# A change to a kernel

A Trainium2 kernel in Tile. Each change is traced through the code before it is run; then its result is given, and at the end why.

## The inputs

From the reference program:

~~~python
D_MODEL = 1024
BATCH = 1
SEQ = 512
DEPTH = 2
CHUNK = 64
Q_BLOCK = 128
N_MIXERS = 2
SB_HEADS = 16
SB_HEAD_DIM = D_MODEL // SB_HEADS
DIFF_HEADS = 8
DIFF_HEAD_DIM = D_MODEL // (2 * DIFF_HEADS)
DIFF_V_DIM = 2 * DIFF_HEAD_DIM
ROPE_THETA = 500000.0
ROT_DIM = DIFF_HEAD_DIM // 4
D_FF = -(-8 * D_MODEL // (3 * 256)) * 256
EPS = 1e-6
NEG_INF = -1e30
N_SB = (DEPTH + 1) // 2
N_DIFF = DEPTH // 2
DEPTH_2 = 1
NORM_EPS = 1e-6
POOL_WINDOWS = (2, 4, 8, 16)
POOL_GROUPS = 4
POOL_WIDTH = D_MODEL // 2
POOL_GROUP_DIM = POOL_WIDTH // POOL_GROUPS
ATTN_HEADS = 8
ATTN_HEAD_DIM = 64
ATTN_WIDTH = ATTN_HEADS * ATTN_HEAD_DIM
SSD_HEAD_DIM = 64
SSD_WIDTH = D_MODEL
SSD_HEADS = SSD_WIDTH // SSD_HEAD_DIM
SSD_GROUPS = 2
SSD_STATE = 128
SSD_CONV = 4
SSD_CHUNK = 128
SSD_CONV_CH = SSD_WIDTH + 2 * SSD_GROUPS * SSD_STATE
N_BRANCH = 3
FFN_DIM = 2816
FFN_CONV = 3
IN_TOTAL = sum(IN_SPLITS)
_drawn_inputs = setup_inputs
def setup_inputs(seed=0):
    out = dict(first_inputs(seed))
    for name, value in second_inputs(seed + 1).items():
        if name != "x":
            out[name + "_2"] = value
    return out
def setup_inputs(seed=0):
    import zlib
    import numpy as np
    out = dict(_drawn_inputs(seed))
    spreads = {}
    factors = {'q_norm': 4.804,
     'k_norm': 4.826,
     'lambda_k1': 175.104,
     'lambda_q2': 6.997,
     'lambda_k2': 8.0,
     'sub_norm': 4.884,
     'norm_mix_2': 4.574,
     'ssd_conv_b_2': 6.147,
     'ssd_norm_2': 23.5,
     'norm_ffn_2': 6.045,
     'ffn_conv_b_2': 6.19,
     'norm_final_2': 25.535,
     'lambda_q1': 64.0,
     'ssd_d_2': 64.0,
     'pool_scale_2': 2.715}
    for name, (base, spread) in spreads.items():
        noise = np.random.default_rng([zlib.crc32(name.encode()), seed]).standard_normal(out[name].shape)
        drawn = base * np.exp(spread * noise) if base else spread * noise
        out[name] = jnp.asarray(drawn.astype(out[name].dtype))
    for name, factor in factors.items():
        out[name] = (out[name] * factor).astype(out[name].dtype)
    return out
~~~

## The kernel

This version passes the check below. Parts that the changes do not touch are left out, as marked.

~~~python
import math
from contextlib import ExitStack
import numpy as np
import concourse.bass as bass
import concourse.tile as tile
from concourse import mybir
F32 = mybir.dt.float32
F32R = mybir.dt.float32r
BF16 = mybir.dt.bfloat16
I32 = mybir.dt.int32
AF = mybir.ActivationFunctionType
ALU = mybir.AluOpType
AX = mybir.AxisListType
PSUM = bass.MemoryType.PSUM
P = 128
S = 512
D = 1024
NK = D // P
NT = S // P
FF = 2816
NF = FF // P
HF = NF // 2
EPS = 1e-6
# ... lines 24 to 30 stand in the diff
    row, col = i[:, None], i[None, :]
    c[:, C_ID:C_ID + P] = np.eye(P)
    c[:, C_TRI:C_TRI + P] = row <= col
    for h in range(24):
        for part in range(3):
            c[32 * part + h, C_SEL + h] = 1.0
    for g in range(4):
        w = 2 << g
        c[:, C_CNT + 16 * g:C_CNT + 16 * g + 16] = 1.0 / np.minimum(np.arange(16) + 1, w)
    c[:, C_INVF:C_INVF + 8] = np.array(
        [1.0, 0.1939227432012558, 0.03760603070259094, 0.007292664609849453, 0.0014142135623842478,
# ... lines 42 to 55 stand in the diff
    a = _off
    _off += n
    return a
V_AN0, V_FN0, V_AN1, V_FN1 = _cols(8), _cols(8), _cols(8), _cols(8)
V_NM, V_NF, V_NL = _cols(8), _cols(8), _cols(8)
V_PS, V_CW, V_CB, V_SN, V_SD = _cols(4), _cols(48), _cols(12), _cols(8), _cols(8)
# ... lines 62 to 66 left out
def vec_table(a):
    v = np.zeros((P, V_W), np.float32)
    def put(c, x):
        x = np.asarray(x).reshape(-1, P)
# ... lines 71 to 77 left out
    put(V_CB, a["ssd_conv_b_2"][0]); put(V_SN, a["ssd_norm_2"][0])
    put(V_SD, np.repeat(a["ssd_d_2"][0], 64))
# ... lines 80 to 83 left out
    for c, n in ((V_GQ, "q_norm"), (V_GK, "k_norm")):
        g = np.array(a[n][0])
        g[:16] = 1.0
        put(c, np.concatenate([g, g]))
    for i, n in enumerate(("lambda_q1", "lambda_q2", "lambda_k1", "lambda_k2")):
# ... lines 89 to 97 left out
def pack(w):
    K, N = w.shape
    return np.ascontiguousarray(
        w.reshape(K // P, P, N // P, P).transpose(2, 1, 0, 3)).reshape(N // P, P, K)
def packm(w):
    K, N = w.shape
    return np.ascontiguousarray(
        w.reshape(2, 4, P, N // 256, 256).transpose(3, 0, 2, 1, 4)).reshape(N // 256 * 2, P, 1024)
def packd(w):
    return np.ascontiguousarray(
        w.reshape(2, HF, P, NK, P).transpose(0, 3, 2, 1, 4)).reshape(2 * NK, P, HF * P)
def ilv(a, b):
    return np.ascontiguousarray(np.stack([a, b], 1)).reshape(-1, *a.shape[1:])
def layout(a):
    o = {}
    o["xT"] = np.ascontiguousarray(a["x"][0].T)
    o["pos"] = np.ascontiguousarray(a["positions"][0].reshape(NT, P).T)
    o["cst"] = const_table()
    o["msk"] = mask_table()
# ... lines 117 to 125 left out
    c = np.cumsum([0, 512, 512, 512, 512, 8, 1024, 1536, 16, 3072])
# ... lines 127 to 130 left out
    fd = np.zeros((D, P), np.float32)
# ... lines 132 to 137 left out
    o["b_pm"] = np.ascontiguousarray(a["pool_mix_2"][0].transpose(1, 0, 2)).reshape(P, 512)
# ... lines 139 to 146 left out
L1_ORDER = "p0 s0 s1 m0 p1 s2 m1 s3 o0 m2 p2 s4 o1 m3 s5 o2 m4 p3 s6 o3 m5 s7 o4 m6 o5 m7 o6 o7"
class Net:
    def __init__(self, ctx, tc, d, out):
        self.tc, self.nc, self.d, self.out = tc, tc.nc, d, out
        self.n = 0
        self.tabs, self.lam = None, None
        e = ctx.enter_context
        self.cp = e(tc.tile_pool(name="cp", bufs=1))
        self.wp = e(tc.tile_pool(name="wp", bufs=3))
        self.hp = e(tc.tile_pool(name="hp", bufs=1))
        self.tp = e(tc.tile_pool(name="tp", bufs=2))
        self.pp = e(tc.tile_pool(name="pp", bufs=1, space=PSUM))
    def nm(self, s):
        self.n += 1
        return f"{s}_{self.n}"
    def tl(self, pool, shape, dt, tag, bufs):
        return pool.tile(shape, dt, tag=tag, bufs=bufs, name=self.nm(tag))
    def ps(self, tag="mm"):
        return self.pp.tile([P, 512], F32, tag=tag, bufs={"mm": 2, "a": 2, "b": 2, "c": 1, "o": 1}[tag], name=self.nm(tag))
    def tmp(self, tag="tmp", bufs=4, shape=(P, 512), dt=F32):
        return self.tl(self.tp, list(shape), dt, tag, bufs)
    def v(self, c):
        return self.vec[:, c:c + 1]
    def split(self, hi, lo, src, gain=None):
        nc = self.nc
        if gain is None:
            nc.scalar.copy(hi, src)
            nc.vector.tensor_tensor(lo, src, hi.bitcast(F32), ALU.subtract)
        else:
            nc.scalar.activation(hi, src, AF.Copy, scale=gain)
            nc.vector.scalar_tensor_tensor(lo, src, gain, hi.bitcast(F32), ALU.mult, ALU.subtract)
    def fetch_w(self, ap, F):
        raw = self.wp.tile([P, F], F32, tag="raw", bufs=3, name=self.nm("raw"))
        self.nc.sync.dma_start(raw, ap)
        return raw
    def load_w(self, ap, F):
        raw = self.early.pop(0) if self.early else self.fetch_w(ap, F)
        hi = self.wp.tile([P, F], F32R, tag="whi", bufs=3, name=self.nm("whi"))
        lo = self.wp.tile([P, F], F32R, tag="wlo", bufs=3, name=self.nm("wlo"))
        self.split(hi, lo, raw)
        return hi, lo
    def mm3(self, ps, w, rhs, ks, first=True, last=True):
        hi, lo = w
        for n, (j, k) in enumerate(ks):
            rh, rl = rhs(k)
            c = slice(j * P, j * P + P)
            f, z = first and n == 0, last and n == len(ks) - 1
            self.nc.tensor.matmul(ps, hi[:, c], rh, start=f, stop=False)
            self.nc.tensor.matmul(ps, hi[:, c], rl, start=False, stop=False)
            self.nc.tensor.matmul(ps, lo[:, c], rh, start=False, stop=z)
    def h(self, k):
        return self.hh[k], self.hl[k]
    def proj(self, ap, rhs=None, nk=NK, tag="mm"):
        ps = self.ps(tag)
        w = self.load_w(ap, nk * P)
        self.mm3(ps, w, rhs or self.h, [(j, j) for j in range(nk)])
# ... lines 203 to 210 left out
    def proj_tok(self, ap, c, evac, tag="mm"):
        w = [self.load_w(ap[2 * c + i], 1024) for i in range(2)]
        for tp in range(2):
            ps = self.ps(tag)
            for t in (2 * tp, 2 * tp + 1):
                o = ps[:, (t % 2) * 256:(t % 2) * 256 + 256]
                tk = slice(t * P, t * P + P)
                for k in range(NK):
                    hi, lo = w[k // 4]
                    wc = slice((k % 4) * 256, (k % 4) * 256 + 256)
                    hh, hl = self.hh[k][:, tk], self.hl[k][:, tk]
                    self.nc.tensor.matmul(o, hh, hi[:, wc], start=t % 2 == 0 and k == 0, stop=False)
                    self.nc.tensor.matmul(o, hh, lo[:, wc], start=False, stop=False)
# ... lines 224 to 226 left out
    def rsqrt(self, out, m, t, ln=False):
        nc = self.nc
        if ln:
            nc.scalar.activation(t, m, AF.Ln)
            nc.scalar.activation(out, t, AF.Exp, scale=-0.5)
# ... lines 232 to 235 left out
        nc.vector.tensor_scalar(t, t, -0.5, 1.5, ALU.mult, ALU.add)
        nc.vector.tensor_tensor(out, out, t, ALU.mult)
    def setup(self, early):
# ... lines 239 to 243 left out
        for k in range(NK):
            t = self.tl(self.hp, [P, S], F32, "x", NK)
            nc.sync.dma_start(t, self.d["xT"][k * P:(k + 1) * P, :])
            self.x.append(t)
            if k in (1, 4) and early:
                self.early.append(self.fetch_w(self.d[early][len(self.early)], 1024))
# ... lines 250 to 257 stand in the diff
        warm = self.tmp("sq", 2, (P, 512), BF16)
        nc.gpsimd.memset(warm, 0.0)
        ps = self.ps("o")
        for i in range(12):
            nc.tensor.matmul(ps, warm[:, :P], warm, start=i == 0, stop=i == 11)
    def norm(self, g, tok=False, first=False, ln=False):
        nc = self.nc
        self.hh, self.hl = [], []
        acc = self.tmp("acc", 1)
        def square(k):
            if k == 0:
                nc.scalar.activation(acc, self.x[0], AF.Square)
            else:
                sq = self.tmp("sq", 2)
                nc.scalar.activation(sq, self.x[k], AF.Square)
                (nc.vector if first else nc.gpsimd).tensor_tensor(acc, acc, sq, ALU.add)
        for k in range(NK):
            hh = self.tl(self.hp, [P, S], F32R, "hh", NK)
            hl = self.tl(self.hp, [P, S], F32R, "hl", NK)
            self.split(hh, hl, self.x[k], self.v(g + k))
            self.hh.append(hh)
            self.hl.append(hl)
            if not first:
                square(k)
        if first:
# ... lines 283 to 290 left out
    def rms_tok(self, accs, ln=False):
        nc = self.nc
        ps = self.ps("o")
        todo = [(c, a) for a in accs for c in range(NT)]
        for n, (c, a) in enumerate(todo):
# ... lines 296 to 298 left out
        nc.vector.tensor_scalar(m, ps.rearrange("p (c k) -> p c k", k=P)[:, :, 0], 1.0 / D, EPS, ALU.mult, ALU.add)
# ... lines 300 to 302 left out
        for c in range(NT):
            k = slice(c * P, c * P + P)
# ... lines 305 to 309 left out
    def rms_row(self, acc, n):
        nc = self.nc
        ps = self.ps("o")
        nc.tensor.matmul(ps, self.ones, acc, start=True, stop=True)
        m, t, r = self.tmp("sq", 2), self.tmp("sq", 2), self.tmp("rB", 2)
        nc.vector.tensor_scalar(m, ps, 1.0 / n, EPS, ALU.mult, ALU.add)
        self.rsqrt(r, m, t)
        return r
    def add_x(self, k, ps):
        self.nc.vector.tensor_tensor(self.x[k], self.x[k], ps, ALU.add)
# ... lines 320 to 322 left out
    LO, HI = slice(0, 64), slice(64, 128)
    def stack_q(self, lp, src, gain=None, tag="qk", bufs=10):
        out = []
        for a, b in ((self.LO, self.HI), (self.HI, self.LO)):
            q = self.tl(lp, [P, S], F32R, tag, bufs)
            g = None if gain is None else gain[a]
            self.split(q[a], q[b], src[a], g)
            out.append(q)
        return out
    def stack_k(self, lp, src, gain=None, tag="qk", bufs=10):
        nc = self.nc
        lo = self.tl(lp, [P, S], F32R, tag, bufs)
        out = []
        for a, b in ((self.LO, self.HI), (self.HI, self.LO)):
            k = self.tl(lp, [P, S], F32R, tag, bufs)
            g = None if gain is None else gain[a]
            self.split(k[a], lo[a], src[a], g)
# ... lines 340 to 371 stand in the diff
                    ps = self.proj(self.d["l0_qk"][2 * p + i], tag="a" if p == 1 else "mm")
                    t = self.tl(lp, [P, S], F32, "qt", 2)
                    nc.vector.tensor_tensor(t, ps, self.rB, ALU.mult)
                    qk.append(f(lp, t, bufs=12))
                if p % 2 == 0:
                    v = self.tl(lp, [P, NT, 256], F32, "v", 2)
                    self.proj_tok(self.d["l0_v"], p // 2, lambda t, ps: nc.scalar.activation(
                        v[:, t, :], ps, AF.Copy, scale=self.rT[:, t:t + 1]), tag="b" if p == 0 else "mm")
                ws = []
                for hh in range(2):
                    w = {}
# ... lines 383 to 403 stand in the diff
                oh.append(h_)
                ol.append(l_)
            self.out_proj("l0_o", lambda k: (oh[k], ol[k]))
            self.lam_pair()
    def pv_T(self, lp, ws, v, c):
        nc = self.nc
        o = self.ps("o")
        for n, st in enumerate((((0, 0, 0),), ((1, 1, 0),), ((2, 2, 0), (3, 3, 256)))):
            wT = []
            N = st[-1][2] + (NT - st[-1][1]) * P
            for u in range(2):
                ps = self.ps("b")
                for kt, i0, off in st:
                    for i in range(i0, NT):
                        nc.tensor.transpose(ps[:, off + (i - i0) * P:off + (i - i0 + 1) * P],
                                            ws[u][i][:, kt * P:kt * P + P], self.id)
                t = self.tl(lp, [P, S], F32, "wT", 4)
                if n == 0:
                    nc.vector.tensor_copy(t[:, :N], ps[:, :N])
                else:
                    nc.scalar.copy(t[:, :N], ps[:, :N])
                wT.append(t)
            for kt, i0, off in st:
                for u in range(2):
                    nc.tensor.matmul(o[64 * u:64 * u + 64, i0 * P:], v[:, kt, c + 64 * u:c + 64 * u + 64],
                                     wT[u][:, off:off + (NT - i0) * P], start=kt == 0, stop=kt == NT - 1)
        return o
    def reduce_turns(self, r, k, step):
# ... lines 432 to 434 left out
        nc.vector.tensor_scalar(k, k, magic, None, ALU.add)
        nc.vector.tensor_scalar(k, k, -magic, None, ALU.add)
        for c in (6.28125, 0.001934051513671875, 1.2556658e-06):
            nc.vector.scalar_tensor_tensor(r, k, -c * step, r, ALU.mult, ALU.add)
    def rope_tables(self):
        nc, lp = self.nc, self.rt
        if self.tabs:
            return
        def t(name, shape=(P, NT, 8), dt=F32):
            return lp.tile(list(shape), dt, name="rt_" + name)
# ... lines 445 to 447 left out
        r, k, sn, cs = t("r"), t("k"), t("sn"), t("cs")
        nc.vector.tensor_tensor(r, posf[:, :, None].to_broadcast([P, NT, 8]),
                                self.cst[:, None, C_INVF:C_INVF + 8].to_broadcast([P, NT, 8]), ALU.mult)
# ... lines 451 to 455 left out
        nc.vector.tensor_scalar(k, k, -1.0, math.pi / 2, ALU.mult, ALU.add)
        nc.scalar.activation(cs, k, AF.Sin)
        tabs = []
        for i in range(2):
            g = [self.vec[:, None, V_ROT + 16 * i + 8 * j:V_ROT + 16 * i + 8 * j + 8].to_broadcast([P, NT, 8])
                 for j in range(2)]
            row = []
            for n, (f, gg) in enumerate(((cs, g[0]), (sn, g[1]), (cs, g[1]), (sn, g[0]))):
                o = t(f"{i}{n}")
                nc.vector.tensor_tensor(o, f, gg, ALU.mult)
                row.append(o)
            tabs.append(row)
# ... lines 468 to 474 left out
    def lam_pair(self):
        nc, lp = self.nc, self.cp
        if self.lam is not None:
            return
        pr, t, lam = (lp.tile([P, 2], F32, name=n) for n in ("lpr", "lt", "lam"))
        nc.vector.tensor_tensor(pr, self.vec[:, V_LAM:V_LAM + 2], self.vec[:, V_LAM + 2:V_LAM + 4], ALU.mult)
        ps = self.ps("c")
        nc.tensor.matmul(ps[:, 0:2], self.ones, pr, start=True, stop=True)
        nc.vector.tensor_copy(pr, ps[:, 0:2])
        self.exp_small(lam, pr, t)
        nc.vector.tensor_tensor(lam[:, 1:2], lam[:, 1:2], lam[:, 0:1], ALU.subtract)
        nc.vector.tensor_scalar(lam[:, 1:2], lam[:, 1:2], -LAM_INIT, None, ALU.add)
        nc.vector.memset(lam[:, 0:1], 1.0)
        self.lam = lam
    def diff_qk(self, lp, name, c, tab):
        nc = self.nc
        raw = self.tl(lp, [P, NT, 256], F32, "raw", 2)
        self.proj_tok(self.d[name], c, lambda t, ps: nc.scalar.activation(
            raw[:, t, :], ps, AF.Copy, scale=self.rT[:, t:t + 1]))
        ss, m, t_ = (self.tl(lp, [P, 16], F32, n, 2) for n in ("ss", "ssm", "sst"))
        rs = self.tl(lp, [P, 16], F32, "rs", 4)
        for i in range(2):
            sq = self.tmp("sq", 2)
            nc.scalar.activation(sq, raw[:, 2 * i:2 * i + 2, :].rearrange("p t d -> p (t d)"), AF.Square)
            nc.vector.tensor_reduce(ss[:, 8 * i:8 * i + 8], sq.rearrange("p (u d) -> p u d", d=64), AX.X, ALU.add)
        nc.vector.tensor_scalar(m, ss, 1.0 / 64, EPS, ALU.mult, ALU.add)
        self.rsqrt(rs, m, t_, True)
        qv = raw.rearrange("p t (u d) -> p t u d", d=64)
        x1, x2 = qv[:, :, :, 0:8], qv[:, :, :, 8:16]
        pr = []
        for x, f in ((x1, tab[0]), (x2, tab[1]), (x2, tab[2]), (x1, tab[3])):
            o = self.tl(lp, [P, NT, 4, 8], F32, "rp", 5)
            nc.gpsimd.tensor_tensor(o, x, f[:, :, None, :].to_broadcast([P, NT, 4, 8]), ALU.mult)
            pr.append(o)
        nc.gpsimd.tensor_tensor(x1, pr[0], pr[1], ALU.subtract)
        nc.gpsimd.tensor_tensor(x2, pr[2], pr[3], ALU.add)
        if name == "l1_k":
            f = raw.rearrange("p t (u d) -> p (t u) d", d=64)
            nc.vector.tensor_tensor(f, f, rs[:, :, None].to_broadcast([P, 16, 64]), ALU.mult)
        return raw, rs
    def diff_stack(self, lp, f, raw, hh, gain):
        ps = self.ps("c")
        for t in range(NT):
            self.nc.tensor.transpose(ps[:, t * P:t * P + P], raw[:, t, hh * P:hh * P + P], self.id)
# ... lines 519 to 525 stand in the diff
            tabs, lam = self.tabs, self.lam
            gs = lp.tile([P, 1], F32, name="gs")
            nc.vector.tensor_scalar(gs, self.v(V_SUB), 1.0 - LAM_INIT, None, ALU.mult)
            self.norm(V_AN1, tok=True, ln=True)
            out, chunks, stacks, maps = [], {}, {}, {}
            def project(c):
                q, rs = self.diff_qk(lp, "l1_q", c, tabs[0])
                k, _ = self.diff_qk(lp, "l1_k", c, tabs[1])
                sc, nsc = (self.tl(lp, [P, NT, 4], F32, n, 3) for n in ("sc", "nsc"))
                rv = rs.rearrange("p (t u) -> p t u", u=4)
                nc.vector.tensor_scalar(sc, rv, 0.125, None, ALU.mult)
                nc.vector.tensor_scalar(nsc, rv, -0.125, None, ALU.mult)
                v = self.tl(lp, [P, NT, 256], F32, "v", 2)
                self.proj_tok(self.d["l1_v"], c, lambda t, ps: nc.scalar.activation(
                    v[:, t, :], ps, AF.Copy, scale=self.rT[:, t:t + 1]))
                chunks[c] = q, k, sc, nsc, v
            def stack(h):
                q, k = chunks[h // 2][:2]
                stacks[h] = (self.diff_stack(lp, self.stack_q, q, h % 2, self.v(V_GQ)),
# ... lines 545 to 558 stand in the diff
            N = grp[-1][1] + (grp[-1][0] + 1) * P
            G = len(grp)
            mx, bi, sm, rc = (self.tl(lp, [P, G, 2], F32, f"{t}{G}", 3) for t in ("mx", "bi", "sm", "rc"))
# ... lines 562 to 572 stand in the diff
                for j, (i, off) in enumerate(grp):
                    n = (i + 1) * P
                    nc.scalar.activation(e[u][:, off:off + n], zs[u][:, off:off + n], AF.Exp,
                                         scale=sc[:, i, u:u + 1], bias=bi[:, j, u:u + 1], accum_out=sm[:, j, u:u + 1])
            nc.vector.reciprocal(rc, sm)
            nc.vector.tensor_tensor(rc, rc, lam[:, None, :].to_broadcast([P, G, 2]), ALU.mult)
            for j, (i, off) in enumerate(grp):
                n = (i + 1) * P
                w[i] = a[:, off:off + n]
                nc.vector.tensor_scalar(w[i], w[i], rc[:, j, 0:1], None, ALU.mult)
                nc.vector.scalar_tensor_tensor(w[i], e[1][:, off:off + n], rc[:, j, 1:2], w[i],
                                               ALU.mult, ALU.add)
        return w
    def diff_out(self, lp, A, v, gs):
# ... lines 587 to 601 left out
        nc.vector.tensor_reduce(ss, on.rearrange("p (t d) -> p t d", d=P), AX.X, ALU.add)
        nc.vector.tensor_scalar(m, ss, 1.0 / P, EPS, ALU.mult, ALU.add)
        self.rsqrt(r, m, t_, True)
        nc.vector.tensor_tensor(on.rearrange("p (t d) -> p t d", d=P), o.rearrange("p (t d) -> p t d", d=P),
                                r[:, :, None].to_broadcast([P, NT, P]), ALU.mult)
        ps = self.ps("c")
        for t in range(NT):
            nc.tensor.transpose(ps[:, t * P:t * P + P], on[:, t * P:t * P + P], self.id)
        h_, l_ = self.tl(lp, [P, S], F32R, "oh", 8), self.tl(lp, [P, S], F32R, "ol", 8)
        self.split(h_, l_, ps, gs)
        return h_, l_
    def rates(self, lp, pt):
        nc = self.nc
        R = 24
        def t(name, shape=(P, NT, R), dt=F32, pool=pt):
            return pool.tile(list(shape), dt, name="r_" + name)
        def row(c):
            return self.vec[:, None, c:c + R].to_broadcast([P, NT, R])
        fd = t("fd", (P, S))
        nc.scalar.copy(fd, self.proj(self.d["b_fd"][0]))
        ps = self.ps("a")
        for c in range(NT):
            nc.tensor.transpose(ps[:, c * P:c * P + P], fd[:, c * P:c * P + P], self.id)
        u, a, s, s2, p = (t(n) for n in ("u", "a", "s", "s2", "p"))
        nc.vector.tensor_tensor(u, ps.rearrange("p (c r) -> p c r", r=P)[:, :, :R],
                                self.rT[:, :, None].to_broadcast([P, NT, R]), ALU.mult)
        nc.vector.tensor_tensor(u, u, row(V_FDB), ALU.add)
        nc.vector.tensor_tensor(u, u, row(V_SGN), ALU.mult)
        nc.scalar.activation(a, u, AF.Abs)
        nc.scalar.activation(s, a, AF.Sigmoid, scale=-1.0)
        nc.vector.tensor_scalar(p, s, -1.0, 2.0, ALU.mult, ALU.add)
        nc.vector.reciprocal(p, p)
        nc.vector.tensor_tensor(s, s, p, ALU.mult)
        nc.vector.tensor_tensor(s2, s, s, ALU.mult)
        nc.vector.tensor_scalar(p, s2, 1.0 / 15, None, ALU.mult)
        for k in (13, 11, 9, 7, 5, 3):
            nc.vector.scalar_tensor_tensor(p, p, 1.0 / k, s2, ALU.add, ALU.mult)
        nc.vector.scalar_tensor_tensor(p, p, 1.0, s, ALU.add, ALU.mult)
        nc.vector.tensor_scalar(u, u, 0.0, None, ALU.max)
        sp = t("sp", pool=lp)
        nc.vector.scalar_tensor_tensor(sp, p, 2.0, u, ALU.mult, ALU.add)
        co, ct = t("co", (P, R)), t("ct", (P, R))
        self.exp_small(co, self.vec[:, V_ALOG:V_ALOG + R], ct)
        nc.vector.scalar_tensor_tensor(a, sp, -1.0, co[:, None, :].to_broadcast([P, NT, R]), ALU.mult, ALU.mult)
        pre = t("pre")
        nc.gpsimd.memset(pre, 0.0)
        for c in range(1, NT):
            nc.vector.tensor_tensor(pre[:, c, 0:8], pre[:, c - 1, 0:8], a[:, c - 1, 0:8], ALU.add)
        flat = "p c r -> p (c r)"
        ps, tot = self.ps("a"), self.ps("a")
        W = NT * R
        nc.tensor.matmul(ps[:, :W], self.cst[:, C_TRI:C_TRI + P], a.rearrange(flat), start=True, stop=False)
        nc.tensor.matmul(ps[:, :W], self.ones, pre.rearrange(flat), start=False, stop=True)
        nc.tensor.matmul(tot[:, :W], self.ones, a.rearrange(flat), start=True, stop=True)
        cs = t("cs")
        nc.vector.tensor_copy(cs.rearrange(flat), ps[:, :W])
        tv = tot[:, :W].rearrange("p (c r) -> p c r", r=R)[:, :, 8:R]
        self.dtT = sp[:, :, 8:R]
        self.decT, self.dch = t("decT", (P, NT, 16), pool=lp), t("dch", (P, NT, 16), pool=lp)
# ... lines 661 to 666 stand in the diff
            b = parts[:, :, 32 * i:32 * i + R]
            nc.vector.tensor_copy(b, cs)
            if i < 2:
                nc.vector.tensor_tensor(cs, cs, b, ALU.subtract)
        ps = self.ps("a")
        for c in range(NT):
            nc.tensor.matmul(ps[:, c * P:c * P + P], parts[:, c, :], self.idb, start=c == 0, stop=c == NT - 1)
        self.par = t("par", (P, S), BF16, pool=lp)
        nc.vector.tensor_copy(self.par, ps)
        self.sel, self.sp8, self.sn8, self.sn1 = (t(n, (P, R), BF16, lp) for n in ("sel", "sp8", "sn8", "sn1"))
        for o, f in ((self.sel, 1.0), (self.sp8, 8.0), (self.sn8, -8.0), (self.sn1, -1.0)):
            nc.gpsimd.tensor_scalar(o, self.cst[:, C_SEL:C_SEL + R], f, None, ALU.mult)
    def pool_branch(self, lp, out):
# ... lines 680 to 682 left out
        for g in range(4):
# ... lines 684 to 687 left out
            for k in range(g + 1):
# ... lines 689 to 691 left out
                nc.gpsimd.tensor_tensor(nx[:, d:], cur[:, d:], cur[:, :S - d], ALU.add)
                cur = nx
            df = self.tl(lp, [P, S], F32, "pd", 2)
            cn = self.cst[:, C_CNT + 16 * g:C_CNT + 16 * g + 16]
            nc.vector.tensor_tensor(df[:, :16], cur[:, :16], cn, ALU.mult)
            nc.vector.tensor_tensor(df[:, :16], df[:, :16], v[:, :16], ALU.subtract)
            nc.vector.scalar_tensor_tensor(df[:, 16:], cur[:, 16:], 1.0 / w, v[:, 16:], ALU.mult, ALU.subtract)
# ... lines 699 to 711 stand in the diff
                t = self.tl(lp, [P, S], F32, "qt", 2)
                nc.vector.tensor_tensor(t, self.proj(self.d["b_qk"][2 * p + i]), self.rB, ALU.mult)
                qk.append(f(lp, t))
            if p % 2 == 0:
                v = self.tl(lp, [P, NT, 256], F32, "v", 2)
                self.proj_tok(self.d["b_v"], p // 2, lambda t, ps: nc.scalar.activation(
                    v[:, t, :], ps, AF.Copy, scale=self.rT[:, t:t + 1]))
            ws = []
            for hh in range(2):
                h = 2 * p + hh
                w = {}
                ws.append(w)
                for grp in self.GROUPS:
                    z = self.ps("c" if grp[0][0] == 2 else "a")
                    G = len(grp)
                    N = grp[-1][1] + (grp[-1][0] + 1) * P
                    for j, (i, off) in enumerate(grp):
                        n = (i + 1) * P
                        zz = z[:, off:off + n]
                        qs = slice(i * P, i * P + P)
                        nc.tensor.matmul(zz, self.sn8[:, h:h + 1].to_broadcast([P, P]), self.par[:, :n],
# ... lines 733 to 744 stand in the diff
                        w[i] = e[:, off:off + n]
                        nc.scalar.activation(w[i], z[:, off:off + n], AF.Exp, scale=0.125, bias=mx[:, j:j + 1],
                                             accum_out=sm[:, j:j + 1])
                    nc.vector.reciprocal(sm, sm)
                    for j, (i, off) in enumerate(grp):
                        nc.vector.tensor_scalar(w[i], w[i], sm[:, j:j + 1], None, ALU.mult)
            out.append(self.branch_tile(self.pv_T(lp, ws, v, (p % 2) * P)))
    def xbc_tile(self, lp, c, tag, bufs):
        nc = self.nc
        a = self.tl(lp, [P, S], F32, "a0", 2)
        nc.vector.tensor_tensor(a, self.proj(self.d["b_xbc"][c]), self.rB, ALU.mult)
        t = self.conv(lp, a, 4, V_CW + c, 12, V_CB + c, tag, bufs)
        nc.scalar.activation(t, t, AF.Silu)
# ... lines 758 to 764 stand in the diff
            nc.tensor.transpose(ps[:, c * P:c * P + P], BT[:, c * P:c * P + P], self.id)
        bt = self.tl(lp, [P, 3 * P], F32, "bt", 1)
        nc.scalar.copy(bt, ps[:, :3 * P])
        ps = self.ps("b")
        for c in range(NT):
# ... lines 770 to 781 stand in the diff
                sq = self.tmp("sq", 2)
                nc.scalar.activation(sq, y, AF.Square)
                nc.gpsimd.tensor_tensor(acc, acc, sq, ALU.add)
            ys.append(y)
# ... lines 786 to 793 stand in the diff
        nc.scalar.activation(z, z, AF.Silu)
        x = self.xbc_tile(lp, t, "y", 5)
        hs = slice(2 * t, 2 * t + 2)
        ps = self.ps("b")
        for c in range(NT):
            nc.tensor.transpose(ps[:, c * P:c * P + P], x[:, c * P:c * P + P], self.id)
        xd = self.tl(lp, [P, NT, 2, 64], F32, "xd", 2)
        nc.vector.tensor_tensor(xd, ps.rearrange("p (c h d) -> p c h d", c=NT, h=2),
                                self.dtT[:, :, hs][:, :, :, None].to_broadcast([P, NT, 2, 64]), ALU.mult)
        xe = self.tl(lp, [P, NT - 1, 2, 64], F32, "xe", 1)
        nc.gpsimd.tensor_tensor(xe, xd[:, :NT - 1], self.decT[:, :NT - 1, hs][:, :, :, None].to_broadcast(
            [P, NT - 1, 2, 64]), ALU.mult)
        ps = self.ps("b")
        for c in range(NT - 1):
            nc.tensor.matmul(ps[:, c * P:c * P + P], bt[:, c * P:c * P + P], xe[:, c].rearrange("p h d -> p (h d)"),
                             start=c == 0, stop=c == NT - 2)
        H = self.tl(lp, [P, NT - 1, P], F32, "H", 2)
        nc.vector.tensor_copy(H[:, 0], ps[:, 0:P])
        for c in range(1, NT - 1):
            for j in range(2):
# ... lines 814 to 835 stand in the diff
                             self.par, start=True, stop=True)
        eb = self.tl(lp, [P, S], F32, "eb", 1)
        nc.scalar.activation(eb[:, P:], ps[:, P:], AF.Exp)
        yo = self.ps("c")
        for c in range(1, NT):
            for j in range(2):
                b = 64 * j
                nc.tensor.matmul(yo[b:b + 64, c * P:c * P + P], H[:, c - 1, b:b + 64], CT[:, c * P:c * P + P],
                                 start=c == 1, stop=c == NT - 1)
        nc.vector.tensor_tensor(eb[:, P:], eb[:, P:], yo[:, P:], ALU.mult)
        nc.vector.scalar_tensor_tensor(x, x, self.v(V_SD + t), yd, ALU.mult, ALU.add)
        nc.gpsimd.tensor_tensor(x[:, P:], x[:, P:], eb[:, P:], ALU.add)
        nc.gpsimd.tensor_tensor(x, x, z, ALU.mult)
        return x
    def merge(self, b, m, name, br, split=None):
        nc = self.nc
        for j in range(NK):
            gt = self.tl(self.bp, [P, S], F32, "gt", 3)
            nc.vector.tensor_tensor(gt, self.proj(self.d["b_gate"][NK * b + j]), self.rB, ALU.mult)
            nc.scalar.activation(gt, gt, AF.Sigmoid)
            ps = self.proj(self.d[name][j], lambda k: br[k], len(br))
            if b == 0:
                m.append(self.tl(self.hp, [P, S], F32, "x", NK))
                nc.vector.tensor_tensor(m[j], ps, gt, ALU.mult)
            else:
                nc.vector.tensor_tensor(gt, ps, gt, ALU.mult)
                nc.gpsimd.tensor_tensor(m[j], m[j], gt, ALU.add)
            if split:
                split(j)
    def mixer2(self):
# ... lines 866 to 872 stand in the diff
                xs.append(dr.tile([P, S], F32, name=f"xs{k}"))
                nc.sync.dma_start(xs[k], self.x[k])
            m, pool, fox, ssd = [], [], [], []
            with tc.tile_pool(name="b2p", bufs=1, reuse_waits="tile") as lp:
                self.rates(bp, lp)
                self.pool_branch(lp, pool)
# ... lines 879 to 884 stand in the diff
            self.merge(1, m, "b_pa", fox)
            with tc.tile_pool(name="b2m", bufs=1, reuse_waits="tile") as lp:
                mh = []
                def split(j):
                    h_, l_ = self.tl(lp, [P, S], F32R, "mh", NK), self.tl(lp, [P, S], F32R, "ml", NK)
                    self.split(h_, l_, m[j])
                    mh.append((h_, l_))
# ... lines 892 to 897 left out
    def final(self):
        nc = self.nc
        acc, last = self.tmp("acc", 1), self.tmp("sq", 2)
        with self.tc.tile_pool(name="fo", bufs=1, reuse_waits="tile") as lp:
            for k in range(NK):
                if k == 0 or k == NK - 1:
                    nc.scalar.activation(last if k else acc, self.x[k], AF.Square)
                else:
                    sq = self.tmp("sq", 2)
                    nc.scalar.activation(sq, self.x[k], AF.Square)
                    nc.vector.tensor_tensor(acc, acc, sq, ALU.add)
            _, r = self.rms_tok([acc, last])
# ... lines 910 to 917 left out
    def ffn(self, g, gu, dn, conv=False):
        nc = self.nc
        self.norm(g)
        with self.tc.tile_pool(name=gu, bufs=1, reuse_waits="tile") as lp:
            for half in range(2):
                ah, al = [], []
                for j in range(HF):
                    ft = half * HF + j
                    t = []
                    for s in range(2):
# ... lines 928 to 932 left out
                        t.append(a)
# ... lines 934 to 936 left out
                    h_, l_ = self.tl(lp, [P, S], F32R, "ah", 13), self.tl(lp, [P, S], F32R, "al", 13)
                    self.split(h_, l_, sg)
                    if gu == "f0_gu" and ft == 4:
                        self.rope_tables()
                    ah.append(h_)
                    al.append(l_)
                for n in range(NK):
                    ps = self.ps()
                    src = self.d[dn][half * NK + n]
                    rhs = lambda k: (ah[k], al[k])
                    w = self.load_w(src[:, :6 * P], 6 * P)
                    self.mm3(ps, w, rhs, [(j, j) for j in range(6)], last=False)
                    w = self.load_w(src[:, 6 * P:], 5 * P)
                    self.mm3(ps, w, rhs, [(j, 6 + j) for j in range(5)], first=False)
                    self.add_x(n, ps)
    def conv(self, lp, t, taps, wc, stride, bc, tag="cv", bufs=4):
        nc = self.nc
        c = self.tl(lp, [P, S], F32, tag, bufs)
        nc.scalar.activation(c, t, AF.Identity, scale=self.v(wc + stride * (taps - 1)), bias=self.v(bc))
        for k in range(taps - 1):
            sh = taps - 1 - k
            nc.vector.scalar_tensor_tensor(c[:, sh:], t[:, :S - sh], self.v(wc + stride * k), c[:, sh:],
                                           ALU.mult, ALU.add)
        return c
    def run(self, phases):
        self.setup({"L0": "l0_qk"}.get(phases[0]))
        rt = self.tc.tile_pool(name="rt", bufs=1, reuse_waits="tile")
# ... lines 964 to 985 left out
def build(o, phases=PHASES):
# ... lines 987 to 990 left out
    with tile.TileContext(nc, schedule_with_timeline_sim=True) as tc:
        with ExitStack() as ctx:
            Net(ctx, tc, d, out).run(phases)
    return nc
def kernel(**inputs):
    from concourse.bass_utils import run_bass_kernel_spmd
    o = layout({k: np.asarray(v) for k, v in inputs.items()})
    nc = build(o)
    r = run_bass_kernel_spmd(nc, [o], core_ids=[0])
    return np.ascontiguousarray(r.results[0]["outT"].T)[None]
~~~

## The check

Each version is built for the chip and then run in the instruction-level simulator with its race detector on. The run must end, and the outputs must be finite and agree with the reference within bounds. A version can fail by a data race, a semaphore race, a deadlock, NaN or inf, wrong values, a read of memory that it has not written, or a refusal by the build. The simulator fills memory that was never written with NaN and refuses most reads of bytes that still belong to an earlier tile. Tile gives a tile its slot at its first write; tiles of one tag take their slots in the order in which the code first writes them, while other ready work may be reordered; a deadlock over slots is found when the kernel is built.

## Change 1, to the kernel above

~~~diff
--- before.py
+++ after.py
@@ -24,7 +24,7 @@
 NEG = -1e30
 LAM_INIT = 0.8 - 0.6 * math.exp(-0.3 * 1)
 C_ID, C_TRI, C_SEL, C_CNT, C_INVF, C_W = 0, 128, 256, 280, 344, 352
-M_ID, M_MS, M_MC, M_64, M_ML, M_W = 0, 128, 256, 384, 512, 640
+M_ID, M_MC, M_64, M_ML, M_Z, M_W = 0, 128, 256, 384, 512, 1024
 def const_table():
     c = np.zeros((P, C_W), np.float32)
     i = np.arange(P)
@@ -42,14 +42,12 @@
          0.00027424818836152554, 5.3182957344688475e-05, 1.0313385246263351e-05], np.float32)
     return c
 def mask_table():
-    m = np.zeros((P, M_W), np.float32)
     row, col = np.arange(P)[:, None], np.arange(P)[None, :]
-    m[:, M_ID:M_ID + P] = np.eye(P)
-    m[:, M_MS:M_MS + P] = np.where(col >= row, NEG, 0.0)
-    m[:, M_MC:M_MC + P] = np.where(col > row, NEG, 0.0)
-    m[:, M_64:M_64 + P] = np.where(col // 64 > row // 64, NEG, 0.0)
-    m[:, M_ML:M_ML + P] = np.where(row > col, NEG, 0.0)
-    return m
+    return np.concatenate([
+        np.eye(P),
+        np.where(col > row, NEG, 0.0),
+        np.where(col // 64 > row // 64, NEG, 0.0),
+        row <= col], 1).astype(np.float32)
 _off = 0
 def _cols(n):
     global _off
@@ -250,8 +248,9 @@
         nc.sync.dma_start(self.cst, self.d["cst"])
         self.id = self.cst[:, C_ID:C_ID + P]
         self.bfc = cp.tile([P, M_W], BF16, name="bfc")
-        raw = self.fetch_w(self.d["msk"], M_W)
-        nc.vector.tensor_copy(self.bfc, raw)
+        raw = self.fetch_w(self.d["msk"], 4 * P)
+        nc.gpsimd.memset(self.bfc, 0.0)
+        nc.vector.tensor_copy(self.bfc[:, :4 * P], raw[:, :4 * P])
         self.idb = self.bfc[:, M_ID:M_ID + P]
         self.ones = cp.tile([P, P], F32, name="ones")
         nc.vector.memset(self.ones, 1.0)
@@ -340,32 +339,31 @@
             nc.scalar.copy(k[b], k[a].bitcast(F32))
             out.append(k)
         return out, lo
-    def qk(self, z, q, k, u, i, n, first):
+    def qk(self, z, q, k, u, grp, first=True):
         (ks, lo), a = k, (self.LO, self.HI)[u]
-        qs = slice(i * P, i * P + P)
-        self.nc.tensor.matmul(z, q[u][:, qs], ks[u][:, :n], start=first, stop=False)
-        self.nc.tensor.matmul(z, q[u][a, qs], lo[a, :n], start=False, stop=False)
-    def qk_pair(self, zs, q, k, grp, mask):
-        nc, (ks, lo) = self.nc, k
         for j, (i, off) in enumerate(grp):
             n = (i + 1) * P
             qs = slice(i * P, i * P + P)
-            for u in range(2):
-                nc.tensor.matmul(zs[u][:, off:off + n], q[u][:, qs], ks[u][:, :n], start=j == 0, stop=False)
-                nc.tensor.matmul(zs[u][:, off + i * P:off + n], self.idb, mask, start=False, stop=False)
-        for j, (i, off) in enumerate(grp):
-            n = (i + 1) * P
-            qs = slice(i * P, i * P + P)
-            for u, a in enumerate((self.LO, self.HI)):
-                nc.tensor.matmul(zs[u][:, off:off + n], q[u][a, qs], lo[a, :n], start=False, stop=j == len(grp) - 1)
+            zz = z[:, off:off + n]
+            self.nc.tensor.matmul(zz, q[u][:, qs], ks[u][:, :n], start=first and j == 0, stop=False)
+            self.nc.tensor.matmul(zz, q[u][a, qs], lo[a, :n], start=False, stop=j == len(grp) - 1)
+    def set_mask(self, c, shift=0):
+        self.nc.gpsimd.memset(self.bfc[:, M_Z + 383:], 0.0)
+        self.nc.gpsimd.tensor_copy(self.bfc[:, M_Z + 384 - shift:M_W - shift], self.bfc[:, c:c + P])
+    def mask_max(self, mx, z, i, off):
+        n = (i + 1) * P
+        zz = z[:, off:off + n]
+        self.nc.vector.tensor_tensor_reduce(zz, zz, self.bfc[:, M_W - n:], 1.0, -3e38, ALU.add, ALU.max, mx)
     GROUPS = (((0, 0), (1, 128)), ((2, 0),), ((3, 0),))
     def layer0(self):
         nc = self.nc
         self.norm(V_AN0, tok=True, first=True)
-        ms = self.bfc[:, M_MS:M_MS + P]
         with self.tc.tile_pool(name="l0", bufs=1, reuse_waits="tile") as lp:
             oh, ol = [], []
-            vt = []
+            self.set_mask(M_ID, 1)
+            s1s, ns = [lp.tile([P, S + 1], F32, name=f"s1_{i}") for i in range(3)], 0
+            for t in s1s:
+                nc.gpsimd.memset(t, 0.0)
             for p in range(8):
                 qk = []
                 for i, f in enumerate((self.stack_q, self.stack_k)):
@@ -383,21 +381,21 @@
                     ws.append(w)
                     for grp in self.GROUPS:
                         z = self.ps("c" if grp[0][0] == 2 else "a")
-                        for i, off in grp:
-                            N = off + (i + 1) * P
-                            self.qk(z[:, off:N], *qk, hh, i, N - off, off == 0)
-                            nc.tensor.matmul(z[:, off + i * P:N], self.idb, ms, start=False, stop=(i, off) == grp[-1])
-                        s1 = self.tl(lp, [P, S], F32, "s1", 3)
+                        N = grp[-1][1] + (grp[-1][0] + 1) * P
+                        self.qk(z, *qk, hh, grp)
+                        s1 = s1s[ns % 3]
+                        ns += 1
                         s2 = self.tl(lp, [P, S], F32, "s2", 9)
                         pr = self.tl(lp, [P, S], F32, "pr", 3)
                         nc.scalar.activation(s1[:, :N], z[:, :N], AF.Sigmoid, scale=-0.125)
                         nc.scalar.activation(s2[:, :N], z[:, :N], AF.Sigmoid, scale=0.125)
                         for i, off in grp:
                             n = (i + 1) * P
-                            a = s1[:, off:off + n][:, ::-1]
-                            nc.vector.tensor_tensor_scan(pr[:, off:off + n][:, ::-1], a, a, 1.0, ALU.mult, ALU.bypass)
+                            nc.vector.tensor_tensor_scan(
+                                pr[:, off:off + n][:, ::-1], s1[:, off + 1:off + n + 1][:, ::-1],
+                                self.bfc[:, M_W - n:][:, ::-1], 0.0, ALU.mult, ALU.max)
                             w[i] = s2[:, off:off + n]
-                        nc.gpsimd.tensor_tensor(s2[:, :N - 1], s2[:, :N - 1], pr[:, 1:N], ALU.mult)
+                        nc.gpsimd.tensor_tensor(s2[:, :N], s2[:, :N], pr[:, :N], ALU.mult)
                 o = self.pv_T(lp, ws, v, (p % 2) * P)
                 h_, l_ = self.tl(lp, [P, S], F32R, "oh", 8), self.tl(lp, [P, S], F32R, "ol", 8)
                 self.split(h_, l_, o)
@@ -519,7 +517,7 @@
         return f(lp, ps, gain, bufs=15)
     def layer1(self):
         nc = self.nc
-        m64 = self.bfc[:, M_64:M_64 + P]
+        self.set_mask(M_64)
         with self.tc.tile_pool(name="l1", bufs=1, reuse_waits="tile") as lp:
             self.rope_tables()
             self.lam_pair()
@@ -545,14 +543,14 @@
                              self.diff_stack(lp, self.stack_k, k, h % 2, self.v(V_GK)))
             def smap(h):
                 sc, nsc = (t[:, :, 2 * (h % 2):2 * (h % 2) + 2] for t in chunks[h // 2][2:4])
-                maps[h] = self.diff_map(lp, *stacks[h], sc, nsc, lam, m64)
+                maps[h] = self.diff_map(lp, *stacks[h], sc, nsc, lam)
             def outs(h):
                 out.append(self.diff_out(lp, maps[h], chunks[h // 2][4][:, :, (h % 2) * P:(h % 2) * P + P], gs))
             steps = {"p": project, "s": stack, "m": smap, "o": outs}
             for st in L1_ORDER.split():
                 steps[st[0]](int(st[1:]))
             self.out_proj("l1_o", lambda k: out[k], (0, 3, 5, 7, 8))
-    def diff_map(self, lp, qT, kT, sc, nsc, lam, m64):
+    def diff_map(self, lp, qT, kT, sc, nsc, lam):
         nc = self.nc
         w = {}
         for gi, grp in enumerate(self.GROUPS):
@@ -562,11 +560,10 @@
             a = self.tl(lp, [P, N], F32, f"a{gi}", 3 if gi < 2 else 2)
             e = a, self.tl(lp, [P, S], F32, "e", 2)
             zs = [self.ps("a") for u in range(2)]
-            self.qk_pair(zs, qT, kT, grp, m64)
             for u in range(2):
+                self.qk(zs[u], qT, kT, u, grp)
                 for j, (i, off) in enumerate(grp):
-                    n = (i + 1) * P
-                    nc.vector.tensor_reduce(mx[:, j, u:u + 1], zs[u][:, off:off + n], AX.X, ALU.max)
+                    self.mask_max(mx[:, j, u:u + 1], zs[u], i, off)
             i0 = grp[0][0]
             nc.vector.tensor_tensor(bi, mx, nsc[:, i0:i0 + G, :], ALU.mult)
             for u in range(2):
@@ -661,6 +658,9 @@
         nc.vector.tensor_tensor(self.decT, tv, cs[:, :, 8:R], ALU.subtract)
         nc.scalar.activation(self.decT, self.decT, AF.Exp)
         nc.scalar.activation(self.dch, tv, AF.Exp)
+        self.csT, self.ncT = t("csT", (P, NT, 16), pool=lp), t("ncT", (P, NT, 16), pool=lp)
+        nc.vector.tensor_copy(self.csT, cs[:, :, 8:R])
+        nc.vector.tensor_scalar(self.ncT, cs[:, :, 8:R], -1.0, None, ALU.mult)
         parts = t("parts", (P, NT, P), BF16)
         nc.gpsimd.memset(parts, 0.0)
         for i in range(3):
@@ -699,13 +699,14 @@
             ps = self.ps("b")
             nc.tensor.matmul(ps, pm[:, g * P:g * P + P], df, start=True, stop=True)
             out.append(self.branch_tile(ps, self.v(V_PS + g)))
-    def branch_tile(self, src, gain=None):
-        h_, l_ = self.tl(self.bp, [P, S], F32R, "br", 24), self.tl(self.bp, [P, S], F32R, "br", 24)
+    def branch_tile(self, src, gain=None, more=None):
+        h_, l_ = ((more or self.bp).tile([P, S], F32R, tag="br" + bool(more) * "2", bufs=8 if more else 16,
+                                         name=self.nm("br")) for _ in range(2))
         self.split(h_, l_, src, gain)
         return h_, l_
     def fox_branch(self, lp, out):
         nc = self.nc
-        mc = self.bfc[:, M_MC:M_MC + P]
+        self.set_mask(M_MC)
         for p in range(4):
             qk = []
             for i, f in enumerate((self.stack_q, self.stack_k)):
@@ -733,12 +734,11 @@
                                          start=j == 0, stop=False)
                         nc.tensor.matmul(zz, self.par[:, qs], self.sp8[:, h:h + 1].to_broadcast([P, n]),
                                          start=False, stop=False)
-                        self.qk(zz, *qk, hh, i, n, False)
-                        nc.tensor.matmul(z[:, off + i * P:off + n], self.idb, mc, start=False, stop=j == G - 1)
+                    self.qk(z, *qk, hh, grp, False)
                     mx, sm = (self.tl(lp, [P, G], F32, f"{t}{G}", 3) for t in ("mx", "sm"))
                     e = self.tl(lp, [P, S], F32, "e", 6)
                     for j, (i, off) in enumerate(grp):
-                        nc.vector.tensor_reduce(mx[:, j:j + 1], z[:, off:off + (i + 1) * P], AX.X, ALU.max)
+                        self.mask_max(mx[:, j:j + 1], z, i, off)
                     nc.vector.tensor_scalar(mx, mx, -0.125, None, ALU.mult)
                     for j, (i, off) in enumerate(grp):
                         n = (i + 1) * P
@@ -758,7 +758,6 @@
         return t
     def ssd_group(self, lp, g, out):
         nc = self.nc
-        ml = self.bfc[:, M_ML:M_ML + P]
         BT, CT = (self.xbc_tile(lp, c, "bc", 3) for c in (8 + g, 10 + g))
         ps = self.ps("b")
         for c in range(NT - 1):
@@ -770,12 +769,13 @@
             k = slice(c * P, c * P + P)
             nc.tensor.matmul(ps[:, k], BT[:, k], CT[:, k], start=c == 0, stop=c == NT - 1)
         cb = self.tl(lp, [P, S], F32, "cb", 1)
-        nc.scalar.copy(cb, ps)
+        nc.vector.tensor_tensor(cb.rearrange("p (c l) -> p c l", l=P), ps.rearrange("p (c l) -> p c l", l=P),
+                                self.bfc[:, None, M_ML:M_ML + P].to_broadcast([P, NT, P]), ALU.mult)
         acc = self.tmp("acc", 1)
         ys = []
         for i in range(4):
             t = 4 * g + i
-            y = self.ssd_pair(lp, t, CT, bt, cb, ml)
+            y = self.ssd_pair(lp, t, CT, bt, cb)
             if i == 0:
                 nc.scalar.activation(acc, y, AF.Square)
             else:
@@ -786,8 +786,8 @@
         r = self.rms_row(acc, 512)
         for i, y in enumerate(ys):
             nc.gpsimd.tensor_tensor(y, y, r, ALU.mult)
-            out.append(self.branch_tile(y, self.v(V_SN + 4 * g + i)))
-    def ssd_pair(self, lp, t, CT, bt, cb, ml):
+            out.append(self.branch_tile(y, self.v(V_SN + 4 * g + i), self.bx if g else None))
+    def ssd_pair(self, lp, t, CT, bt, cb):
         nc = self.nc
         z = self.tl(lp, [P, S], F32, "zs", 2)
         nc.vector.tensor_tensor(z, self.proj(self.d["b_z"][t]), self.rB, ALU.mult)
@@ -814,22 +814,23 @@
                 k = slice(64 * j, 64 * j + 64)
                 nc.vector.scalar_tensor_tensor(H[:, c, k], H[:, c - 1, k], self.dch[:, c, 2 * t + j:2 * t + j + 1],
                                                ps[:, c * P + 64 * j:c * P + 64 * j + 64], ALU.mult, ALU.add)
-        yd = self.ps("o")
+        yd, Ls = self.ps("o"), []
         for j in range(2):
-            b, h = 64 * j, 8 + 2 * t + j
+            h = 8 + 2 * t + j
             ps = self.ps("a")
-            nc.tensor.matmul(ps, self.sel[:, h:h + 1].to_broadcast([P, P]), self.par, start=True, stop=False)
+            nc.tensor.matmul(ps, self.sel[:, h:h + 1].to_broadcast([P, P]), self.par, start=True, stop=True)
+            L = self.tl(lp, [P, S], F32, "L", 3)
+            nc.vector.tensor_tensor(L.rearrange("p (c l) -> p c l", l=P), ps.rearrange("p (c l) -> p c l", l=P),
+                                    self.csT[:, :, h - 8:h - 7].to_broadcast([P, NT, P]), ALU.min)
             for c in range(NT):
                 k = slice(c * P, c * P + P)
-                nc.tensor.matmul(ps[:, k], self.par[:, k], self.sn1[:, h:h + 1].to_broadcast([P, P]),
-                                 start=False, stop=False)
-                nc.tensor.matmul(ps[:, k], self.idb, ml, start=False, stop=c == NT - 1)
-            L = self.tl(lp, [P, S], F32, "L", 2)
-            nc.scalar.activation(L, ps, AF.Exp)
+                nc.scalar.activation(L[:, k], L[:, k], AF.Exp, bias=self.ncT[:, c, h - 8:h - 7])
             nc.gpsimd.tensor_tensor(L, L, cb, ALU.mult)
-            for c in range(NT):
-                k = slice(c * P, c * P + P)
-                nc.tensor.matmul(yd[b:b + 64, k], xd[:, c, j], L[:, k], start=c == 0, stop=c == NT - 1)
+            Ls.append(L)
+        for c in range(NT):
+            k = slice(c * P, c * P + P)
+            for j in range(2):
+                nc.tensor.matmul(yd[64 * j:64 * j + 64, k], xd[:, c, j], Ls[j][:, k], start=c == 0, stop=c == NT - 1)
         ps = self.ps("c")
         for j in range(2):
             nc.tensor.matmul(ps[64 * j:64 * j + 64], self.sel[:, 8 + 2 * t + j:9 + 2 * t + j].to_broadcast([P, 64]),
@@ -866,7 +867,7 @@
         nc, tc = self.nc, self.tc
         self.norm(V_NM, tok=True)
         with tc.tile_pool(name="dr", bufs=1, space=bass.MemoryType.DRAM) as dr, \
-                tc.tile_pool(name="b2", bufs=1) as bp:
+                tc.tile_pool(name="b2", bufs=1) as bp, ExitStack() as more:
             self.bp = bp
             xs = []
             for k in range(NK):
@@ -879,6 +880,7 @@
             with tc.tile_pool(name="b2f", bufs=1, reuse_waits="tile") as lp:
                 self.fox_branch(lp, fox)
             self.merge(0, m, "b_pp", pool)
+            self.bx = more.enter_context(tc.tile_pool(name="b2x", bufs=1, reuse_waits="tile"))
             with tc.tile_pool(name="b2s", bufs=1, reuse_waits="tile") as lp:
                 self.ssd_group(lp, 0, ssd)
                 self.ssd_group(lp, 1, ssd)
~~~

### Trace

1. The diff in order.
 - Constants: `M_MS` is dropped, `M_Z`=512 is added, and `M_W` goes from 640 to 1024.
 - `mask_table` returns four 128-column blocks, and the fourth is now a 0/1 table.
 - `setup`: `bfc` is [128,1024] bf16, cleared by GpSimd, with 512 columns copied in by VectorE.
 - `qk` loops over a group and `qk_pair` goes. `set_mask` and `mask_max` are new.
 - `layer0`: three standing `s1` tiles of 513 columns, and a new scan.
 - `layer1`/`diff_map`: masks come through `mask_max`.
 - `rates`: `csT` and `ncT` are added.
 - `branch_tile`: tag `br` goes from 24 to 16 slots, plus `br2` with 8 in a pool `b2x`.
 - `fox_branch`: `mask_max` replaces the mask matmul.
 - `ssd_group`/`ssd_pair`: `cb` is masked by multiplication, decay is built by a min, `L` has 3 slots, and the `yd` matmuls are reordered.

2. Table against constants. The concatenation is eye, `col > row`, 64-blocks, `row <= col`, at columns 0, 128, 256, 384. These match `M_ID, M_MC, M_64, M_ML`. The DRAM array is [128,512] and `fetch_w(..., 4 * P)` matches. Columns 512..1023 of `bfc` come from the memset, which Tile orders before the copy as a write after a write. No column of `bfc` is unwritten.

3. `set_mask` arithmetic. The memset covers 895..1023. The copy goes to 896-shift..1023-shift. With shift 1 that is 895..1022, and column 1023 stays 0. Does the shifted residue at 895 survive into a later mask? The later memset starts at 895, so it is cleared. The source (below 512) and destination do not overlap. GpSimd memset then GpSimd copy touch the same partitions on the same cores, and Tile tracks the overlap anyway. bf16 at byte 1790 meets the element alignment in the Trainium skill's SBUF page. Between layers, older readers of 895.. precede the new write in program order, so Tile's write-after-read tracking covers it.

4. The `layer0` scan. The window is `bfc[:, M_W - n:]`, column j ↔ 1024-n+j. The one in row r sits at 895+r, so j = n-128+r-1 = q-1 for query q = i·128+r. The scan runs from the right with state 0: max(0·s1, 0)=0 for j ≥ q. At j=q-1 the state is 1, then pr[j] = s1[j+1]·pr[j+1]. That is the product over j<m<q, as the old masked scan shifted by one gave, and 0 at masked keys. First trip i=0, r=0: the one would be at 895, outside the window 896.., so the row is all zeros, as a query without earlier keys needs. Middle trip i=1, r=0: window 768.., j=127=q-1, right. Last, i=3, n=512: window 512..1023, fine.

5. Does `s1[:, off + 1:off + n + 1]` read unwritten or non-finite bytes? Group 0, off=0: columns 1..128, where 128 is the next row block's sigmoid, finite, and is multiplied by state 0. off=128, n=256: columns 129..384; 384 is beyond N=384. `ns % 3` follows three groups per head, so tile 0 always has N=384, tile 1 N=384 and tile 2 N=512; columns 384 and 512 stay zero from the memset. 513 columns suffice. No NaN enters. `s2[:, :N]` times `pr[:, :N]`: the scans write 0..127 and 128..383, all N columns.

6. The standing tiles' names `s1_0..2` are distinct, in the style of the `lpr, lt, lam` generator, so three slots exist. Reuse every third group is a write after read that Tile orders: the ScalarE write waits for the scan.

7. `qk` and PSUM flags. At j=0, `start` clears the bank's bits in all quadrants (M=128). At j=1 the first matmul has no start and lands on clear bits at other columns, so it overwrites; its lo matmul adds. In fox the two `par` matmuls per block run first with `start=j == 0`, then `first=False` adds throughout. All columns below N are written. Calls pass `(z, q, k, u, grp)` in the right positions, and `stop` falls on the last matmul.

8. `mask_max` operands: VectorE reads one tensor from PSUM, one from SBUF, and writes fp32 back to PSUM. The Trainium skill's PSUM page allows one PSUM input and 4-byte writes. Output equals input 0 element by element, so in place is safe. Values: score + about -1e30, max started at -3e38, finite. Every row has its diagonal unmasked, so the max is real. Exp then gives 0 on masked keys because PSUM itself was updated. Group blocks are disjoint, so nothing is masked twice. The ScalarE exp waits through Tile on the VectorE write. The argument order of `tensor_tensor_reduce` is not shown; it is consistent in count and type with (out, in0, in1, scale, initial, op, op, accumulator).

9. `csT`/`ncT` are read from `cs` before the `parts` loop subtracts from it, so they hold full values. They live in `bp`, which outlives `b2p`. The bias index h-8 = 2t+j runs 0..15 of 16.

10. Decay. `ps[s,l]`=cs[l] from three bf16 parts. cs falls with l, since `a` is negative. For l ≥ s the min is cs[l], and exp(cs[l]-cs[s]) is the old value. For l < s the min is cs[s], giving exp(0)=1, then times `cb`=0. Could exp overflow in the masked half? The min caps it near 0. The mask `row <= col` with row s and column l agrees with BT·CT laid out [s,l].

11. `yd` now alternates j inside c. Each j starts once at c=0 on its own quadrants (0-63, 64-127), so neither clears the other's bits. These are column tiles with K=128; the skill's collision warning concerns row tiles. The same variable `b` is redefined in the `yo` loop before use. `L` needs two live tiles of three; a fourth waits on matmuls earlier in program order, so no cycle.

12. Branch slots. Pool writes 8 `br`, fox 8: 16 full. `merge(0, ...)` reads all pool tiles before ssd group 0 writes its 8, which take the pool slots. Group 1 writes 8 into `br2`, 8 slots. Fox remains until `merge(1)`. No slot waits on a later reader. `b2x` closes with `more`, before `b2`, and after the nested pools; last in, first out.

13. Space. Growth: `bfc` 768 B everywhere; `layer0` about 96 B for three padded tiles; ssd 2 KiB for `L` and 512 B for rates, while the pool and fox stages lose 16 KiB. `layer0` is the dense one: its pool sums to about 106 KiB above `wp` 36 and `hp` 48 KiB. The remaining total depends on left-out lines (`V_W`, `tmp` use, where `rt` opens), so it cannot be formed; added bytes there are under 1 KiB.

14. Weighing. No printed line yields a race, unwritten read or wrong value. The riskiest new access is the scan's read one column past N, closed by the memset of `s1s` and the fixed rotation of three. Residual risk: the unseen `tensor_tensor_reduce` signature, mixed fp32/bf16 operands, and tight space in `layer0`. The forecast is a pass.

Verdict before the run: it passes the check (chance of passing: 82 in 100).

### Result

The version passed the check.

## Why change 1 passed

A near version produced NaN or inf:

~~~text
NonfiniteError: dt.float32@a_2552_13014_set:[[512, 128], [1, 512]]_acted has 26370 nonfinite elements, 40.2374267578125%
~~~

From that version to this one:

~~~diff
--- before.py
+++ after.py
@@ -659,4 +659,7 @@
         nc.scalar.activation(self.decT, self.decT, AF.Exp)
         nc.scalar.activation(self.dch, tv, AF.Exp)
+        self.csT, self.ncT = t("csT", (P, NT, 16), pool=lp), t("ncT", (P, NT, 16), pool=lp)
+        nc.vector.tensor_copy(self.csT, cs[:, :, 8:R])
+        nc.vector.tensor_scalar(self.ncT, cs[:, :, 8:R], -1.0, None, ALU.mult)
         parts = t("parts", (P, NT, P), BF16)
         nc.gpsimd.memset(parts, 0.0)
@@ -816,12 +819,12 @@
             h = 8 + 2 * t + j
             ps = self.ps("a")
-            nc.tensor.matmul(ps, self.sel[:, h:h + 1].to_broadcast([P, P]), self.par, start=True, stop=False)
+            nc.tensor.matmul(ps, self.sel[:, h:h + 1].to_broadcast([P, P]), self.par, start=True, stop=True)
+            L = self.tl(lp, [P, S], F32, "L", 3)
+            nc.vector.tensor_tensor(L.rearrange("p (c l) -> p c l", l=P), ps.rearrange("p (c l) -> p c l", l=P),
+                                    self.csT[:, :, h - 8:h - 7].to_broadcast([P, NT, P]), ALU.min)
             for c in range(NT):
                 k = slice(c * P, c * P + P)
-                nc.tensor.matmul(ps[:, k], self.par[:, k], self.sn1[:, h:h + 1].to_broadcast([P, P]),
-                                 start=False, stop=c == NT - 1)
-            L = self.tl(lp, [P, S], F32, "L", 3)
-            nc.scalar.activation(L, ps, AF.Exp)
-            nc.vector.scalar_tensor_tensor(L, L, 1.0, cb, ALU.min, ALU.mult)
+                nc.scalar.activation(L[:, k], L[:, k], AF.Exp, bias=self.ncT[:, c, h - 8:h - 7])
+            nc.gpsimd.tensor_tensor(L, L, cb, ALU.mult)
             Ls.append(L)
         for c in range(NT):
~~~

The riskiest place is the masked half of the decay in `ssd_pair`, the positions with l < s. There `cs[l]-cs[s]` is positive, because `a` is `sp` times a negative factor and `cs` falls along the chunk. Change 1 removes the matmul that added `ml` (`NEG`) before `Exp` and masks afterwards by multiplying with `cb`, which is 0 there. That works only if the exponential stays finite.

The line that keeps it finite is the `ALU.min` of `ps` with `self.csT[:, :, h - 8:h - 7]`, taken before `Exp` with `bias=self.ncT[:, c, h - 8:h - 7]`. For l < s the min gives `cs[s]`, so the exponent is about 0 and 1·0 = 0. For l ≥ s it leaves `cs[l]`, and the bias brings the exponent to the old `cs[l]-cs[s]`.

The near version formed the whole difference in PSUM with `self.sn1`, ran `nc.scalar.activation(L, ps, AF.Exp)`, and only then applied `L, L, 1.0, cb, ALU.min, ALU.mult`. By then the overflow to inf had already happened in the activation. Its message names `a_2552`, the form of name that `self.ps("a")` gives, read over 512 fp32 columns and ending in `_acted`, 40.2% non-finite. In the lines that differ, the only activation of such a tile over all 512 columns is that `Exp` of `ps`. The share fits: a strict triangle of a 128 block is 49.6%, and not every masked entry need overflow. The deciding rule, clamp before the exponential, comes from the code; that the checker stops on a non-finite intermediate comes from the message.

On a chip. No chip run of this version is shown, and a pass in the simulator leaves that open.

The trace in hindsight. The forecast was right. Step 10 decided it: "The min caps it near 0", with the mask orientation checked. One false step. Step 13 says "the pool and fox stages lose 16 KiB": `br` goes from 24 to 16 slots of 2 KiB, which is 16 KiB, but `b2` also gains `csT` and `ncT`, 512 B, so the net in `b2` is 15.5 KiB; the step books that 512 B to ssd alone. Step 13's `layer0` total rested on left-out lines, and step 8's operand order of `tensor_tensor_reduce` on a guess; the build and run settle both for this version, as they do the mixed fp32 and bf16 operands. Step 14 ranked the scan's read past N as riskiest; the near failure shows the overflow was the closer danger.

To carry over. When an additive mask before an exponential is replaced by a multiplication after it, check that the masked entries are bounded before the exponential; a min applied to its result comes too late for a checker that rejects non-finite intermediates.
